# A change to a kernel

A Trainium2 kernel in raw Bass. Each change is traced through the code before it is run; then its result is given, and at the end why.

## The inputs

From the reference program:

~~~python
D_MODEL = 1024
BATCH = 1
SEQ = 256
DEPTH = 2
GDN_HEADS = 8
GDN_DK = 128
GDN_DV = 128
GDN_QK = GDN_HEADS * GDN_DK
GDN_WIDTH = GDN_HEADS * GDN_DV
GDN_CONV_CH = 2 * GDN_QK + GDN_WIDTH
CONV_WIDTH = 5
CHUNK = 64
DIFF_HEADS = 8
DIFF_DH = 64
DIFF_DV = 2 * DIFF_DH
DIFF_QK = DIFF_HEADS * 2 * DIFF_DH
DIFF_WIDTH = DIFF_HEADS * DIFF_DV
Q_BLOCK = 128
ROPE_THETA = 500000.0
ROPE_DIM = DIFF_DH // 4
EPS = 1e-6
_SEG = (GDN_QK, GDN_QK, GDN_WIDTH, 4 * GDN_HEADS, GDN_WIDTH,
        DIFF_QK, DIFF_QK, DIFF_WIDTH, DIFF_WIDTH, D_MODEL, D_MODEL)
N_IN = sum(_SEG)
SPLIT_IDX = tuple(sum(_SEG[:i + 1]) for i in range(len(_SEG) - 1))
DEPTH_2 = 1
MIX_WIDTH = D_MODEL
POOL_WIDTH = MIX_WIDTH // 2
POOL_WINDOWS = (2, 4, 8, 16)
N_POOL_GROUPS = len(POOL_WINDOWS)
POOL_GROUP_DIM = POOL_WIDTH // N_POOL_GROUPS
ATTN_WIDTH = MIX_WIDTH - POOL_WIDTH
HEAD_DIM = 64
N_ATTN_HEADS = ATTN_WIDTH // HEAD_DIM
DILATED_BRANCHES = ((128, 1), (512, 4), (2048, 16))
ATTN_BLOCK = 128
def setup_inputs(seed=0):
    out = dict(first_inputs(seed))
    for name, value in second_inputs(seed + 1).items():
        if name != "x":
            out[name + "_2"] = value
    return out
def setup_inputs(seed=0):
    import zlib
    import numpy as np
    out = dict(_drawn_inputs(seed))
    spreads = {}
    factors = {'diff_subln_w': 3.834,
     'b_router_2': 2.678,
     'b_gate_up_2': 8.0,
     'b_down_2': 8.0,
     'g_ple_2': 7.592}
    for name, (base, spread) in spreads.items():
        noise = np.random.default_rng([zlib.crc32(name.encode()), seed]).standard_normal(out[name].shape)
        drawn = base * np.exp(spread * noise) if base else spread * noise
        out[name] = __import__('jax').numpy.asarray(drawn.astype(out[name].dtype))
    for name, factor in factors.items():
        out[name] = (out[name] * factor).astype(out[name].dtype)
    return out
~~~

## The kernel

This version passes the check below. Parts that the changes do not touch are left out, as marked.

~~~python
import math
from contextlib import ExitStack
import numpy as np
import concourse.bass as bass
from concourse import mybir
F32 = mybir.dt.float32
I32 = mybir.dt.int32
ALU = mybir.AluOpType
ACT = mybir.ActivationFunctionType
AXX = mybir.AxisListType.X
P = 128
S = 256
NT = S // P
D = 1024
KC = D // P
DEPTH = 2
H = 8
PAIRS = 4
NB = 512
CH = 3 * D
CB = CH // P
TAPS = 5
# ... lines 23 to 28 left out
BASE = 16
LOW, TOP = 4, 3
EPS = 1e-6
NE = 32
# ... lines 33 to 40 left out
DIFF_SCALE = 64 ** -0.5
C_ID, C_TRI, C_STRICT, C_IOTA, C_LVL = 0, 128, 384, 512, 640
C_M16 = C_LVL + TOP * 2 * P
C_BLK = C_M16 + 2 * P
# ... lines 45 to 51 stand in the diff
    j = np.arange(P)[:, None]
# ... lines 53 to 93 left out
def block_kernel(nc, a, out):
    ctx = ExitStack()
    with ctx:
# ... lines 97 to 99 left out
        def s(name):
            if name not in sems:
                sems[name] = ctx.enter_context(nc.semaphore(name))
            return sems[name]
# ... lines 104 to 110 stand in the diff
        def await_once(eng, signal):
            for name, signals in ONCE.items():
                if signal in signals:
                    eng.wait_ge(s(name), signals.index(signal) + 1)
# ... lines 115 to 119 left out
            def do(self, ins):
                self.n += 1
                ins.then_inc(self.sem, 1)
            def fence(self, but=0):
                self.eng.wait_ge(self.sem, self.base + self.n - but)
            def link(self, ins):
                self.do(ins)
                self.fence()
# ... lines 128 to 140 left out
        hT = sb("hT", [P, KC, S])
        c_main = sb("c_main_sb", [P, C_N])
        ident = c_main[:, C_ID:C_ID + P]
# ... lines 144 to 153 left out
        ones = sb("ones", [P, P])
        vec = sb("vec", [P, V_N])
        conv_wT = sb("conv_wT", [P, DEPTH * TAPS * CB])
        small = sb("small", [P, 64])
# ... lines 158 to 163 stand in the diff
        sinb = sb("sinb", [P, NT, ROPE_HALF])
        wab = sb("wab", [P, DEPTH * KC * 4 * H])
        ab = sb("ab", [P, 4, NT, H])
# ... lines 167 to 174 left out
        rel = sb("rel", [33, H])
        pos_i = sb("pos_i", [P, NT], I32)
        scratch = nc.dram_tensor("bias_scratch", (H, P, NB), F32).ap()
        rows_scratch = nc.dram_tensor("rows_scratch", (2 * H * 4, P), F32).ap()
        region = sb("region", [P, 19552 + KC * NB])
        def view(at, n):
            return region[:, at:at + n]
        qb, kb, vb = (view(n * NT * D, NT * D).rearrange("p (t c) -> p t c", t=NT) for n in range(3))
# ... lines 183 to 189 left out
        mT = view(6144, KC * S).rearrange("p (k t) -> p k t", k=KC)
        W0 = 12384
        def wk(n, k=1):
            return view(W0 + int(n * NB), int(k * NB))
# ... lines 194 to 200 left out
        def qkv_unit(u):
            return conv_b[:, 2 * u:2 * u + 2, PAD:PAD + S]
# ... lines 203 to 216 left out
        Lc, Uc = (wk(10 + n).rearrange("p (d k c) -> p d k c", d=2, c=BASE) for n in range(2))
# ... lines 218 to 223 stand in the diff
        T, V = units(T_f), units(V_f)
# ... lines 225 to 232 left out
        mz, zc = wk(19), wk(20)
        mg = [wk(n) for n in (4, 5, 12, 13)]
        z2 = view(0, 4096).rearrange("p (s t c) -> p s t c", s=4, t=NT)
        xn2 = view(4096, 2048).rearrange("p (t c) -> p t c", t=NT)
# ... lines 237 to 239 left out
        count = view(11264, 512)
# ... lines 241 to 247 stand in the diff
        h2 = view(0, 2048).rearrange("p (t c) -> p t c", t=NT)
# ... lines 249 to 252 left out
        gm, uc, sg, ysb = (view(4608 + n * NB, NB) for n in range(4))
# ... lines 254 to 260 left out
        logits, m_gt, m_eq, msk, gates, pre0, pre1, ranks = (te(8128 + 64 * n) for n in range(8))
# ... lines 262 to 267 left out
        brow = view(9568, 32)
        b_down = view(9600, 1024)
        grow = view(6144, 1024)
        ptok = view(11648, 512).rearrange("p (t c) -> p t c", t=NT)
        pT = view(12160, 512).rearrange("p (k t) -> p k t", k=2)
        pl = [view(12672 + n * NB, NB) for n in range(4)]
        xn3 = view(14720, 2048).rearrange("p (t c) -> p t c", t=NT)
        grow_l = view(16768, 1024)
        pb = [ctx.enter_context(nc.psum_tensor(f"bank{n}", [P, NB], F32)) for n in range(8)]
        block = ctx.enter_context(nc.Block())
        LAYER_TILES, seen = [], [0] * SLOTS
        for pos in range(26):
# ... lines 280 to 300 left out
        def tile_read(l, pos):
# ... lines 302 to 307 left out
            if pos < 24:
# ... lines 309 to 315 stand in the diff
                sp.dma_start(dst, src, **kw).then_inc(s(name), 16)
# ... lines 317 to 324 stand in the diff
                load(wab[:, l * 256:(l + 1) * 256].rearrange("p (k n) -> p k n", k=KC),
                     a["w_in"][l, :, AB:AB + 4 * H].rearrange(lay, p=P), "const_in")
                for off, n, src in ((R_GDN, P, a["gdn_norm_w"][l:l + 1, :]), (R_SUB, P, a["diff_subln_w"][l:l + 1, :]),
# ... lines 328 to 330 left out
                    load(rows[:, l * R_N + off:l * R_N + off + n], src.broadcast_to([P, n]), "const_in")
# ... lines 332 to 337 stand in the diff
                load(dst, src, f"w_in_slot{slot}")
                read[slot] = reader
            for l in range(DEPTH):
                for pos in range(26):
                    slot = LAYER_TILES[pos][0]
                    load_tile(slot_w(slot), tile_src(l, pos).rearrange(lay, p=P), slot, tile_read(l, pos))
                    if pos == 4:
                        sp.wait_ge(s("gpT_sb"), l + 1)
                        load(rows_scratch, gpT, "rows_stored")
                        sp.wait_ge(s("rows_stored"), 16 * (l + 1))
# ... lines 348 to 355 stand in the diff
                          ("z2_ps", 2 * (n + 1)))
# ... lines 357 to 360 left out
            sp.wait_ge(s("x_added"), 4 * DEPTH)
# ... lines 362 to 371 stand in the diff
            def bias_rows_in(row):
# ... lines 373 to 415 left out
            sp.wait_ge(s("stored"), 16 * NT)
        @block.tensor
        def _(pe):
            def w_wait(l, pos):
# ... lines 420 to 431 stand in the diff
                for k in range(n_k):
                    mm = pe.matmul(dst, lhs(k), w(k), start=(k == 0), stop=(k == n_k - 1))
                return mm
            def blk(ap):
                return lambda t, k: ap[:, t, k * P:(k + 1) * P]
# ... lines 437 to 439 left out
            for l in range(DEPTH):
                last = pe.transpose(pb[1][:, l * P:l * P + TAPS * CB], wk(0)[0:TAPS * CB, (1 + l) * P:(2 + l) * P],
                                    ident[0:TAPS * CB, 0:TAPS * CB])
            last.then_inc(once("vec_ps"), 1)
# ... lines 444 to 451 stand in the diff
                mm.then_inc(s("ab_ps"), 1)
                for u in range(12):
                    if u % 2 == 0:
                        w = w_wait(l, u // 2)
                    if u >= 4:
                        pe.wait_ge(s("qkv_sb"), l * 12 + u - 3)
                    for b in range(2):
# ... lines 459 to 464 stand in the diff
                            g_d = ab[:, 2 + d, :, :].rearrange("p t h -> p (t h)")
# ... lines 466 to 649 left out
                for g in range(2):
# ... lines 651 to 655 left out
                    for kind in range(2):
                        w = w_wait(l, 18 + 4 * g + kind)
                        src = (yaT, ybT)[kind]
                        for t in range(NT):
                            if g == 1:
# ... lines 661 to 682 stand in the diff
                    slot = MIX_SLOTS[u // 2]
                    pe.wait_ge(s(f"w_in_slot{slot}"), 16 * LOADED[slot])
                if u >= 4:
                    pe.wait_ge(s("z2_sb_act" if t == 0 else "z2_sb_dve"), (u - 4) // 2 + 1)
# ... lines 687 to 738 left out
            mm.then_inc(once("boutT_ps"), 1)
            await_once(pe, "boutT")
            for u in range(4):
                t, slot = u // 2, MIX_SLOTS[4 + u % 2]
# ... lines 743 to 750 stand in the diff
            mm.then_inc(once("logits_ps"), 1)
            await_once(pe, "mask_sb")
# ... lines 753 to 776 left out
            def combine():
                for hf in range(2):
                    for t in range(NT):
                        mm = pe.matmul(pb[4 + 2 * t + hf][:, :], CT[hf * 64:(hf + 1) * 64, t, :], ysb[hf * 64:(hf + 1) * 64, :],
# ... lines 781 to 786 stand in the diff
            pe.wait_ge(s("rounds_known"), 1)
            rounds = pe.value_load(rounds_i[0:1, 0:1], min_val=1, max_val=ROUNDS)
            n_items = pe.snap(rounds * NE)
            with pe.Fori(0, n_items) as i:
# ... lines 791 to 822 left out
                for j in range(2):
# ... lines 824 to 828 left out
                                           start=(j == 0 and c == 0), stop=(j == 1 and c == 3))
# ... lines 830 to 844 stand in the diff
                for g in range(2):
                    if t == 0:
                        pe.wait_ge(s(f"w_in_slot{g}"), 16 * (LOADED[g] + 1 + n_items))
                    product(pb[2 * g + t][:, :], lambda k: hT[:, k, t * P:(t + 1) * P], lambda k: slot_w(g)[:, k, :]).then_inc(s("ple_ps"), 1)
# ... lines 849 to 851 left out
        def _(act):
            me = Steps(act, "act_steps")
# ... lines 854 to 866 stand in the diff
                    if added:
                        act.wait_ge(s(added), 2 * (t + 1))
                    steps.do(act.activation(junk[:, t, :], x[:, t, :], ACT.Square, accum_out=ss[:, t:t + 1]))
                steps.fence()
                ss_rstd(steps)
# ... lines 872 to 889 left out
            for t in range(NT):
# ... lines 891 to 902 stand in the diff
                in_layer.do(act.activation(ab_t[:, 1], ab_t[:, 1], ACT.Ln, bias=one1))
                in_layer.do(act.activation(ab[:, 0:2], ab[:, 0:2], ACT.Exp, scale=-1.0))
                act.activation(ea[:, :, :], rows[:, l * R_N + R_ALOG:l * R_N + R_ALOG + 16].rearrange("p (d h) -> p d h", d=2),
                               ACT.Exp).then_inc(s("ab_exp"), 1)
# ... lines 907 to 916 left out
                def unit_rnorms(i):
# ... lines 918 to 920 left out
                    act.activation(qk_rn[i % 2], pb[6 + i % 2][:, :], ACT.Ln, bias=eps).then_inc(s("qk_ln"), 1)
                    act.wait_ge(s("qk_ln"), l * 8 + i + 1)
                    act.activation(qk_rn[i % 2], qk_rn[i % 2], ACT.Exp, scale=-0.5).then_inc(s("qk_rn"), 1)
                def decay_exp(n):
# ... lines 925 to 932 stand in the diff
# ... lines 933 to 936 left out
                act.activation(gend[:, :], gend[:, :], ACT.Exp).then_inc(s("gcum_sb"), 1)
                for n in range(4):
                    decay_exp(n)
# ... lines 940 to 946 stand in the diff
# ... lines 947 to 1036 left out
                def gate_exps(g, t):
# ... lines 1038 to 1044 left out
                    for m in range(2):
                        last = act.activation(mg[2 * t + m], mg[2 * t + m], ACT.Exp, scale=-1.0)
                    last.then_inc(s("merge_exp"), 1)
                gate_exps(0, 0)
                copies16(4 * l + 1, lambda k: (yaT[:, k, :], 1.0))
                copies16(4 * l + 2, lambda k: (ybT[:, k, :], 1.0))
# ... lines 1051 to 1076 stand in the diff
            await_once(act, "pmix_ps")
            for g in range(4):
                last = act.activation(mixT[:, g, :], pb[2 + g // 2][:, (g % 2) * S:(g % 2 + 1) * S], ACT.Copy,
                                      scale=vec[:, V_POOL + g:V_POOL + g + 1])
# ... lines 1081 to 1087 left out
            for i in range(PAIRS):
# ... lines 1089 to 1099 left out
                for m in range(2):
                    last = act.activation(aT2[:, 4 * m:4 * m + 4, :], units(pb[3 + m][:, :]), ACT.Copy)
                last.then_inc(s("at_pT"), 1)
# ... lines 1103 to 1110 stand in the diff
            last.then_inc(once("gate_exp"), 1)
            await_once(act, "gatesT_ps")
            act.activation(gatesT[0:NE, :], pb[2][0:NE, 0:2 * P], ACT.Copy).then_inc(once("gatesT"), 1)
# ... lines 1114 to 1124 left out
            with act.Fori(0, n_items) as i:
                act.wait_ge(s("g_clamped"), i + 1)
                act.activation(sg, gm, ACT.Sigmoid, scale=1.702).then_inc(s("sig"), 1)
                gathered(i + 2)
                turned(i + 2)
# ... lines 1130 to 1139 stand in the diff
                me.link(act.activation(rstd[:, t:t + 1], ss[:, t:t + 1], ACT.Ln, bias=eps, scale=1.0 / D))
                act.activation(rstd[:, t:t + 1], rstd[:, t:t + 1], ACT.Exp, scale=-0.5).then_inc(s("rstd"), 1)
            for u in range(4):
                act.wait_ge(s("ple_low"), u + 1)
# ... lines 1144 to 1150 left out
        def _(dve):
            me = Steps(dve, "dve_steps")
            in_layer = Steps(dve, "dve_layer_steps")
            in_conv = Steps(dve, "dve_conv_steps")
# ... lines 1155 to 1176 stand in the diff
            me.fence()
            me.link(dve.memset(one1, 1.0))
            dve.wait_ge(s("const_in"), 16 * NCONST)
            me.link(dve.tensor_copy(cosb[:, :, 0:1], pos_i[:, :].unsqueeze(2)))
            dve.tensor_scalar(ones[:, 0:1], ones[:, 0:1], 1.0, None, ALU.mult).then_inc(once("ones_set"), 1)
# ... lines 1182 to 1196 left out
            dve.tensor_scalar(sinb[:, :, :], sinb[:, :, :], 1.0, None, ALU.mult).then_inc(once("angles"), 1)
# ... lines 1198 to 1204 left out
            dve.tensor_scalar(lam_s, lam_s, 1.0, None, ALU.mult).then_inc(once("lam_sums"), 1)
            await_once(dve, "lam_exp")
            lam2 = lam_s.rearrange("p (l a) -> p l a", a=2)
            me.link(dve.tensor_tensor(neg_lam.unsqueeze(2), lam2[:, :, 1:2], lam2[:, :, 0:1], ALU.subtract))
# ... lines 1209 to 1220 stand in the diff
                z = ab[:, 2:4]
# ... lines 1222 to 1228 left out
                in_layer.link(dve.tensor_tensor(ab_t[:, 0], ab_t[:, 0], ab_t[:, 1], ALU.add))
# ... lines 1230 to 1235 stand in the diff
                        dve.wait_ge(s("silu_sb"), l * 12 + u - 1)
                    for j in range(TAPS):
                        for m in range(2):
                            b = 2 * u + m
                            src, dst = conv_b[:, b, j:j + S], conv_o[u % 2][:, m * S:(m + 1) * S]
# ... lines 1241 to 1251 left out
                def silu_unit(u):
# ... lines 1253 to 1260 stand in the diff
                        dve.wait_ge(s("gcum_ps"), l + 1)
# ... lines 1262 to 1443 left out
                def z_clamp(n):
# ... lines 1445 to 1451 stand in the diff
                        ins = dve.tensor_tensor(conv_b[:, (m + 1) * H + n, PAD:PAD + S], mz[:, m * S:(m + 1) * S], zc[:, m * S:(m + 1) * S], ALU.mult)
# ... lines 1453 to 1497 left out
                def gate_clamp(g, t):
# ... lines 1499 to 1506 stand in the diff
                    for m in range(2):
                        in_layer.do(dve.tensor_tensor(mg[2 * t + m], mg[2 * t + m], pb[2 * m + t][:, :], ALU.mult))
                    in_layer.fence()
                    dve.tensor_tensor(qb[:, t, g * NB:(g + 1) * NB], mg[2 * t], mg[2 * t + 1], ALU.add).then_inc(s("merged"), 1)
# ... lines 1511 to 1516 left out
                for t in range(NT):
# ... lines 1518 to 1538 stand in the diff
                    dve.wait_ge(s("at_pT_ps"), n - 1)
# ... lines 1540 to 1566 left out
            for u in range(4):
                dve.wait_ge(s("xm_ps"), u + 1)
                xs = x[:, u // 2, (u % 2) * NB:(u % 2 + 1) * NB]
# ... lines 1570 to 1585 stand in the diff
            dve.tensor_scalar(rt[:, 0:2].unsqueeze(2), top8[:, :, 0:1], -1.0, None, ALU.mult).then_inc(once("top_neg"), 1)
# ... lines 1587 to 1593 left out
            for sh in (1, 2, 4, 8, 16):
                r2.do(dve.tensor_copy(dst[:, :, 0:sh], src[:, :, 0:sh]))
                r2.link(dve.tensor_tensor(dst[:, :, sh:NE], src[:, :, sh:NE], src[:, :, 0:NE - sh], ALU.add))
                src, dst = dst, (pre1 if dst is pre0 else pre0)
            for t in range(NT):
# ... lines 1599 to 1604 stand in the diff
            r2.link(dve.tensor_reduce(rt[:, 6:8], gates, AXX, ALU.add))
# ... lines 1606 to 1649 left out
            for u in range(4):
# ... lines 1651 to 1667 stand in the diff
                if u < 3:
# ... lines 1669 to 1714 left out
~~~

## The check

Each version is built for the chip and then run in the instruction-level simulator with its race detector on. The run must end, and the outputs must be finite and agree with the reference within bounds. A version can fail by a data race, a semaphore race, a deadlock, NaN or inf, wrong values, a read of memory that it has not written, or a refusal by the build. The simulator fills memory that was never written with NaN and refuses most reads of bytes that still belong to an earlier tile.

## Change 1, to the kernel above

~~~diff
--- before.py
+++ after.py
@@ -45,7 +45,7 @@
 C_ID16 = C_BLK + P
 C_MISC = C_ID16 + BASE
 C_N = C_MISC + 12
-V_NORM, V_MIX, V_FFN, V_PLE, V_POOL, V_N = 0, 16, 24, 32, 40, 44
+V_NORM, V_MIX, V_FFN, V_PLE, V_FIN, V_POOL, V_N = 0, 16, 24, 32, 40, 48, 52
 V_BANK = (0, 0, 1)
 GATE_BANKS = ((4, 6), (5, 7))
 def shape_constants():
@@ -104,7 +104,7 @@
         ONCE = {
             "pe_once": ("vec_ps", "pool_ps", "pmix_ps", "boutT_ps", "logits_ps", "rank_ps", "gatesT_ps", "pT_ps"),
             "act_once": ("sincos", "vec_sb", "lam_exp", "pooled", "pmixed", "boutT", "gate_exp", "gatesT", "pT_sb"),
-            "dve_once": ("ones_set", "angles", "lam_sums", "top_neg", "mask_sb", "gates_sb"),
+            "dve_once": ("ones_set", "angles", "lam_sums", "mix_gain", "top_neg", "mask_sb", "gates_sb"),
         }
         def once(signal):
             return next(s(name) for name, signals in ONCE.items() if signal in signals)
@@ -158,6 +158,7 @@
         eps, one1, ss, rstd = small[:, 0:1], small[:, 1:2], small[:, 4:6], small[:, 6:8]
         st_o, rs_o = small[:, 8:10], small[:, 10:12]
         mx, nmx, ssum, rsum = small[:, 12:16], small[:, 16:20], small[:, 20:24], small[:, 24:28]
+        rstd2, r12 = small[:, 38:40], small[:, 40:42]
         lam_s, neg_lam = small[:, 28:32], small[:, 32:34]
         st_d, rs_d = small[:, 34:36], small[:, 36:38]
         cosb = sb("cosb", [P, NT, ROPE_HALF])
@@ -218,6 +219,9 @@
         Bc = [wk(n).rearrange("p (d k c) -> p d k c", d=2, c=BASE) for n in (12, 20)]
         tc = wk(21).rearrange("p (d k c) -> p d k c", d=2, c=BASE)
         gp, gpT = wk(15)[:, 0:64], wk(15)[0:64, 64:64 + P]
+        rr_in, rr = wk(16, 0.5).rearrange("p (t c) -> p t c", t=NT), wk(16.5, 0.5)
+        bucket = wk(13)[0:33, :]
+        bias_at = [17, 18, 19, 20, 21, 10, 11, 12]
         Us_f = [wk(n) for n in range(2)]
         Us = [units(f) for f in Us_f]
         T_f, V_f = wk(2), wk(3)
@@ -241,7 +245,6 @@
         wpool = view(11776, 512).rearrange("p (g c) -> p g c", g=4)
         bout = view(12288, 1024)
         bias2 = view(13312, 4096)
-        bucket = view(17920, NB)[0:33, :]
         qkT2 = view(17920, 512)
         aT2 = units(view(18432, 1024))
         p2 = [view(4096 + n * 1024, 1024) for n in range(2)]
@@ -309,7 +312,7 @@
                 return "merge_ps1", l * 8 + pos - 15
             return "xo_ps", l * 4 + pos - 21
         lay = "(k p) n -> p k n"
-        NCONST = 7 + DEPTH * 7 + 2
+        NCONST = 8 + DEPTH * 7 + 2
         @block.sync
         def _(sp):
             def load(dst, src, name, **kw):
@@ -317,8 +320,9 @@
             load(c_main[:, :], a["c_main"], "const_in")
             load(x[:, :, :], a["x"][0].rearrange("(t p) c -> p t c", p=P), "const_in")
             load(wk(0)[V_NORM:V_MIX, 0:P], a["norm_w"].rearrange("l (k p) -> (l k) p", p=P), "const_in")
-            for row, name in ((V_MIX, "g_mix_2"), (V_FFN, "g_ffn_2"), (V_PLE, "g_ple_2")):
-                load(wk(0)[row:row + 8, 0:P], a[name].rearrange("l (k p) -> (l k) p", p=P), "const_in")
+            for row, name in ((V_MIX, "g_mix_2"), (V_FFN, "g_ffn_2"), (V_PLE, "g_ple_2"), (V_FIN, "final_norm_w")):
+                src = a[name] if name != "final_norm_w" else a[name].rearrange("(l n) -> l n", l=1)
+                load(wk(0)[row:row + 8, 0:P], src.rearrange("l (k p) -> (l k) p", p=P), "const_in")
             load(wk(0)[V_POOL:V_N, 0:P], a["pool_scale_2"].rearrange("l (k p) -> (l k) p", p=P), "const_in")
             for l in range(DEPTH):
                 load(wk(0)[0:TAPS * CB, (1 + l) * P:(2 + l) * P], a["conv_w"][l].rearrange("w (b p) -> (w b) p", p=P), "const_in")
@@ -332,6 +336,7 @@
             load(rel[0:32, :], a["rel_bias_2"], "const_in")
             load(pos_i[:, :], a["positions"][0].rearrange("(t p) -> p t", p=P), "const_in", allow_slow_non_contiguous=True)
             read = {}
+            load(bucket, a["c_bucket"], "bucket_in")
             def load_tile(dst, src, slot, reader):
                 if slot in read:
                     sp.wait_ge(s(read[slot][0]), read[slot][1])
@@ -348,8 +353,12 @@
                         for rows_of, dst, name in ((0, E_all, "g_rows_in"), (4 * H, LT_all, "b_rows_in")):
                             load(dst.rearrange("p h u c -> p (h u c)"),
                                  rows_scratch[rows_of:rows_of + 4 * H, :].rearrange("(o r) c -> o (r c)", o=1).broadcast_to([P, 4 * H * P]), name)
+                    if l == 0 and pos == 6:
+                        sp.wait_ge(s("bias_rows"), H)
+                        for h0, h1 in ((0, 5), (5, H)):
+                            load(scratch[h0:h1].rearrange("h p n -> p h n"),
+                                 wk(bias_at[h0], h1 - h0).rearrange("p (h n) -> p h n", n=NB), "bias_stored")
             sp.wait_ge(s("z_gated"), 8 * DEPTH)
-            load(bucket, a["c_bucket"], "bucket_in")
             load(grow_l, a["final_norm_w"].rearrange("(o n) -> o n", o=1).broadcast_to([P, D]), "fnorm_in")
             for n in range(4):
                 load_tile(slot_w(MIX_SLOTS[n]), a["w_in_2"][0, :, n * NB:(n + 1) * NB].rearrange(lay, p=P), MIX_SLOTS[n],
@@ -362,10 +371,8 @@
             load(band, a["c_band"].rearrange("(t p) (g c) -> p t g c", p=P, g=4), "mix_in")
             load(count.rearrange("p (t c) -> p t c", t=NT), a["c_count"].rearrange("(t p) c -> p t c", p=P), "mix_in")
             load(wpool, a["w_pool_2"][0].rearrange("g p c -> p g c"), "mix_in")
-            sp.wait_ge(s("bias_rows"), H)
-            load(scratch.rearrange("h p n -> p h n"), view(0, H * NB).rearrange("p (h n) -> p h n", h=H), "bias_stored")
-            sp.wait_ge(s("bias_stored"), 16)
-            sp.wait_ge(s("normed"), 2 * DEPTH + 2)
+            sp.wait_ge(s("bias_stored"), 32)
+            sp.wait_ge(s("x_final"), NT)
             for t in range(NT):
                 src = bass.AP(scratch.tensor, 255 - t * P, [[NB - 1, P], [P * NB, H], [1, S]])
                 load(bias2.rearrange("p (h t k) -> p h t k", h=H, t=NT)[:, :, t, :], src, "mix_in")
@@ -420,12 +427,15 @@
                 slot, k = LAYER_TILES[pos]
                 pe.wait_ge(s(f"w_in_slot{slot}"), 16 * (l * PER_LAYER[slot] + k + 1))
                 return slot_w(slot)
-            def transpose16(src, n):
-                for kp in range(4):
-                    for kk in range(2):
-                        for t in range(NT):
-                            last = pe.transpose(pb[kp][:, (2 * kk + t) * P:(2 * kk + t + 1) * P], src(t, 2 * kp + kk), ident)
-                    last.then_inc(s("tr_ps"), 1)
+            def transpose16(src, n, ready=None, bank=0):
+                for t in range(NT):
+                    if ready:
+                        pe.wait_ge(s(ready[0]), ready[1] + t * ready[2])
+                    for kp in range(4):
+                        for kk in range(2):
+                            last = pe.transpose(pb[bank + kp][:, (2 * kk + t) * P:(2 * kk + t + 1) * P], src(t, 2 * kp + kk), ident)
+                        if t == NT - 1:
+                            last.then_inc(s("tr_ps"), 1)
                 pe.wait_ge(s("tr_act"), 2 * (n + 1))
                 pe.wait_ge(s("tr_dve"), 2 * (n + 1))
             def product(dst, lhs, w, n_k=KC):
@@ -444,8 +454,7 @@
             await_once(pe, "vec_sb")
             for l in range(DEPTH):
                 hb = l * H
-                pe.wait_ge(s("normed"), 2 * (l + 1))
-                transpose16(blk(kb), 4 * l)
+                transpose16(blk(x), 4 * l, ("x_added", 4 * l - 2, 2) if l > 0 else None, 4)
                 for t in range(NT):
                     mm = product(pb[6][:, t * 32:(t + 1) * 32], lambda k: hT[:, k, t * P:(t + 1) * P],
                                  lambda k: wab[:, l * 256 + k * 32:l * 256 + (k + 1) * 32])
@@ -459,6 +468,18 @@
                         c = (2 * (u % 2) + b) * P
                         mm = product(pb[u % 4][:, b * S:(b + 1) * S], lambda k: w[:, k, c:c + P], lambda k: hT[:, k, :])
                     mm.then_inc(s("qkv_ps"), 1)
+                    if u == 0:
+                        pe.wait_ge(s("rr_in"), NT * (l + 1))
+                        for t in range(NT):
+                            mm = pe.matmul(pb[4][:, t * P:(t + 1) * P], rr_in[:, t, :], ident, start=True, stop=True)
+                        mm.then_inc(s("rr_ps"), 1)
+                    elif l == 0 and u in (6, 7):
+                        pe.wait_ge(s("bucket_in"), 16)
+                        for h in range(4 * (u - 6), 4 * (u - 5)):
+                            if h >= 2:
+                                pe.wait_ge(s("bias_rows"), h - 1)
+                            pe.matmul(pb[(4, 7)[h % 2]][:, :], rel[:, h:h + 1].broadcast_to([33, P]), bucket,
+                                      start=True, stop=True).then_inc(s("bias_ps"), 1)
                     if u == 1:
                         pe.wait_ge(s("g_sb"), l + 1)
                         for d in range(2):
@@ -661,22 +682,12 @@
                                 pe.wait_ge(s("merged"), 4 * l + 1 + t)
                             product(pb[2 * kind + t][:, :], lambda k: src[:, k, t * P:(t + 1) * P],
                                     lambda k: w[:, k, :]).then_inc(s(f"merge_ps{t}"), 1)
-                pe.wait_ge(s("merged"), 4 * (l + 1))
-                transpose16(blk(qb), 4 * l + 3)
+                transpose16(blk(qb), 4 * l + 3, ("merged", 4 * l + 3, 1), 4)
                 for u in range(4):
                     t, g = divmod(u, 2)
                     w = w_wait(l, 24 + g)
-                    product(pb[4 + u][:, :], lambda k: mT[:, k, t * P:(t + 1) * P], lambda k: w[:, k, :]).then_inc(s("xo_ps"), 1)
-                pe.wait_ge(s("x_added"), 4 * (l + 1))
-            pe.wait_ge(s("bucket_in"), 16)
-            for h in range(H):
-                if h >= 4:
-                    pe.wait_ge(s("bias_rows"), h - 3)
-                pe.matmul(pb[4 + h % 4][:, :], rel[:, h:h + 1].broadcast_to([33, P]), bucket[0:33, :],
-                          start=True, stop=True).then_inc(s("bias_ps"), 1)
-            pe.wait_ge(s("normed"), 2 * DEPTH + 4)
-            transpose16(blk(xn2), 8)
-            pe.wait_ge(s("bias_rows"), H)
+                    product(pb[u][:, :], lambda k: mT[:, k, t * P:(t + 1) * P], lambda k: w[:, k, :]).then_inc(s("xo_ps"), 1)
+            transpose16(blk(x), 8, ("x_added", 4 * DEPTH - 2, 2), 4)
             for u in range(8):
                 t = u % 2
                 if t == 0:
@@ -743,8 +754,7 @@
                 if t == 0:
                     pe.wait_ge(s(f"w_in_slot{slot}"), 16 * LOADED[slot])
                 product(pb[4 + u][:, :], lambda k: mixT[:, k, t * P:(t + 1) * P], lambda k: slot_w(slot)[:, k, :]).then_inc(s("xm_ps"), 1)
-            pe.wait_ge(s("normed"), 2 * DEPTH + 6)
-            transpose16(blk(h2), 9)
+            transpose16(blk(x), 9, ("x_mixed", 2, 2))
             pe.wait_ge(s("ffn_in"), 16 * 3)
             for t in range(NT):
                 mm = product(pb[0][:, t * NE:(t + 1) * NE], lambda k: hT[:, k, t * P:(t + 1) * P], lambda k: wr[:, k, :])
@@ -781,6 +791,7 @@
                                        start=False, stop=False, skip_group_check=True)
                 mm.then_inc(s("combined"), 1)
             pe.wait_ge(s("onehot"), 1)
+            pe.wait_ge(s("h2_sb"), NT)
             gather()
             pe.wait_ge(s("X_sb"), 1)
             turn_gathered()
@@ -830,15 +841,13 @@
                     mm.then_inc(s("y_ps" if j == 1 else "w_used4"), 1)
             pe.wait_ge(s("y_sb"), n_items + 1)
             combine()
-            pe.wait_ge(s("x_moe"), 4)
             pe.wait_ge(s("ple_in"), 16 * 2)
             for t in range(NT):
                 for k in range(2):
-                    mm = pe.transpose(pb[4][:, k * S + t * P:k * S + (t + 1) * P], ptok[:, t, k * P:(k + 1) * P], ident)
+                    mm = pe.transpose(pb[3][:, k * S + t * P:k * S + (t + 1) * P], ptok[:, t, k * P:(k + 1) * P], ident)
             mm.then_inc(once("pT_ps"), 1)
-            pe.wait_ge(s("normed"), 2 * DEPTH + 8)
-            transpose16(blk(xn3), 10)
             await_once(pe, "pT_sb")
+            transpose16(blk(x), 10, ("x_moe", 2, 2))
             pe.wait_ge(s("w_in_slot2"), 16 * (LOADED[2] + 1 + n_items))
             wp = slot_mem(2)[:, 0:2048].rearrange("p (k n) -> p k n", k=2)
             for t in range(NT):
@@ -854,13 +863,13 @@
             in_layer = Steps(act, "act_layer_steps")
             in_head = Steps(act, "act_head_steps")
             in_merge = Steps(act, "act_merge_steps")
-            def copies16(n, scale):
+            def copies16(n, scale, bank=0):
                 for j, kp in enumerate((0, 2)):
                     act.wait_ge(s("tr_ps"), 4 * n + kp + 1)
                     for kk in range(2):
                         k = 2 * kp + kk
                         dst, sc = scale(k)
-                        last = act.activation(dst, pb[kp][:, kk * S:(kk + 1) * S], ACT.Copy, scale=sc)
+                        last = act.activation(dst, pb[bank + kp][:, kk * S:(kk + 1) * S], ACT.Copy, scale=sc)
                     last.then_inc(s("tr_act"), 1)
             def row_rstd(steps, junk, added=None):
                 for t in range(NT):
@@ -891,12 +900,14 @@
                 square_sum(t)
             for l in range(DEPTH):
                 hb = l * H
+                copies16(4 * l, lambda k: (hT[:, k, :], vec[:, l * KC + V_NORM + k:l * KC + V_NORM + k + 1]), 4)
                 in_layer.fence()
                 ss_rstd(in_layer)
-                copies16(4 * l, lambda k: (hT[:, k, :], vec[:, l * KC + V_NORM + k:l * KC + V_NORM + k + 1]))
                 act.wait_ge(s("ab_ps"), l + 1)
+                act.wait_ge(s("rstd"), l + 1)
                 for t in range(NT):
-                    last = act.activation(ab[:, :, t, :], pb[6][:, t * 32:(t + 1) * 32].rearrange("p (c h) -> p c h", c=4), ACT.Copy)
+                    last = act.activation(ab[:, :, t, :], pb[6][:, t * 32:(t + 1) * 32].rearrange("p (c h) -> p c h", c=4),
+                                          ACT.Copy, scale=rstd[:, t:t + 1])
                 last.then_inc(s("ab_sb"), 1)
                 act.wait_ge(s("ab_neg"), l + 1)
                 in_layer.link(act.activation(ab_t[:, 1], ab_t[:, 1], ACT.Exp))
@@ -925,8 +936,10 @@
                     act.wait_ge(s("gd_diff"), hb + n + 1)
                     act.activation(E_all[:, n], E_all[:, n], ACT.Exp).then_inc(s("gd_ex"), 1)
                 for u in range(12):
-                    act.wait_ge(s("qkv_ps"), l * 12 + u + 1)
-                    act.activation(qkv_unit(u), pb[u % 4][:, :].rearrange("p (b c) -> p b c", b=2), ACT.Copy).then_inc(s("qkv_sb"), 1)
+                    if l == 0 and u in (7, 8):
+                        for h in range(4 * (u - 7), 4 * (u - 6)):
+                            act.wait_ge(s("bias_ps"), h + 1)
+                            act.activation(wk(bias_at[h]), pb[(4, 7)[h % 2]][:, :], ACT.Copy).then_inc(s("bias_rows"), 1)
                     if u > 0:
                         sigmoid_unit(u - 1)
                 unit_squares(0)
@@ -940,7 +953,8 @@
                 for u in range(12):
                     act.wait_ge(s("seg_ps"), l * 12 + u + 1)
                     dst = (qb, kb, vb)[u // 4]
-                    act.activation(dst[:, u % 2, (u // 2 % 2) * NB:(u // 2 % 2 + 1) * NB], pb[u % 4][:, :], ACT.Copy).then_inc(s("seg_sb"), 1)
+                    act.activation(dst[:, u % 2, (u // 2 % 2) * NB:(u // 2 % 2 + 1) * NB], pb[u % 4][:, :], ACT.Copy,
+                                   scale=rstd[:, u % 2:u % 2 + 1]).then_inc(s("seg_sb"), 1)
                     if u in (0, 1, 2, 4):
                         first = 6 if u == 4 else 2 * u
                         for i in (first, first + 1):
@@ -1051,26 +1065,27 @@
                 gate_exps(0, 1)
                 for t in range(NT):
                     gate_exps(1, t)
-                copies16(4 * l + 3, lambda k: (mT[:, k, :], 1.0))
+                copies16(4 * l + 3, lambda k: (mT[:, k, :], 1.0), 4)
                 for t in range(NT):
                     act.wait_ge(s("x_added"), 4 * l + 2 * (t + 1))
                     square_sum(t)
             me.start(0)
-            def bias_copies(hs):
-                for h in hs:
-                    act.wait_ge(s("bias_ps"), h + 1)
-                    act.activation(view(h * NB, NB), pb[4 + h % 4][:, :], ACT.Copy).then_inc(s("bias_rows"), 1)
+            await_once(act, "mix_gain")
+            copies16(8, lambda k: (hT[:, k, :], vec[:, V_MIX + k:V_MIX + k + 1]), 4)
             in_layer.fence()
             ss_rstd(me)
-            bias_copies(range(4))
-            act.wait_ge(s("normed"), 2 * DEPTH + 2)
-            row_rstd(me, xn2)
-            bias_copies(range(4, H))
-            copies16(8, lambda k: (hT[:, k, :], vec[:, V_MIX + k:V_MIX + k + 1]))
-            act.wait_ge(s("bias_stored"), 16)
+            act.wait_ge(s("x_final"), NT)
+            for t in range(NT):
+                me.do(act.activation(xn2[:, t, :], x[:, t, :], ACT.Square, accum_out=ss[:, t:t + 1]))
+            me.fence()
+            me.link(act.activation(rstd2, ss, ACT.Ln, bias=eps, scale=1.0 / D))
+            me.link(act.activation(rstd2, rstd2, ACT.Exp, scale=-0.5))
+            for t in range(NT):
+                act.activation(r12[:, t:t + 1], rstd2[:, t:t + 1], ACT.Copy, scale=rstd[:, t:t + 1]).then_inc(s("r12"), 1)
+            act.wait_ge(s("r12"), NT)
             for u in range(0, 8, 2):
                 act.wait_ge(s("z2_ps"), u + 1)
-                act.activation(z2[:, u // 2, 0, :], pb[4 + u % 4][:, :], ACT.Copy).then_inc(s("z2_sb_act"), 1)
+                act.activation(z2[:, u // 2, 0, :], pb[4 + u % 4][:, :], ACT.Copy, scale=r12[:, 0:1]).then_inc(s("z2_sb_act"), 1)
             await_once(act, "pool_ps")
             act.activation(pooledT[:, 0:NB], pb[0][:, :], ACT.Copy)
             act.activation(pooledT[:, NB:2 * NB], pb[1][:, :], ACT.Copy).then_inc(once("pooled"), 1)
@@ -1103,8 +1118,8 @@
             await_once(act, "boutT_ps")
             act.activation(mixT[:, 4:6, :], pb[0][:, :].rearrange("p (k t) -> p k t", k=2), ACT.Copy)
             act.activation(mixT[:, 6:8, :], pb[1][:, :].rearrange("p (k t) -> p k t", k=2), ACT.Copy).then_inc(once("boutT"), 1)
+            copies16(9, lambda k: (hT[:, k, :], vec[:, V_FFN + k:V_FFN + k + 1]))
             row_rstd(me, h2, "x_mixed")
-            copies16(9, lambda k: (hT[:, k, :], 1.0))
             await_once(act, "top_neg")
             for t in range(NT):
                 last = act.activation(gates[:, t, :], logits[:, t, :], ACT.Exp, bias=rt[:, t:t + 1])
@@ -1130,10 +1145,10 @@
                 act.wait_ge(s("y_ps"), i + 1)
                 act.activation(ysb, pb[2][:, :], ACT.Copy).then_inc(s("y_sb"), 1)
             act.preload_act_table_set("natural_log_exp_and_others")
+            await_once(act, "pT_ps")
+            act.activation(pT, pb[3][:, :].rearrange("p (k t) -> p k t", k=2), ACT.Copy).then_inc(once("pT_sb"), 1)
+            copies16(10, lambda k: (hT[:, k, :], vec[:, V_PLE + k:V_PLE + k + 1]))
             row_rstd(me, xn3, "x_moe")
-            await_once(act, "pT_ps")
-            act.activation(pT, pb[4][:, :].rearrange("p (k t) -> p k t", k=2), ACT.Copy).then_inc(once("pT_sb"), 1)
-            copies16(10, lambda k: (hT[:, k, :], vec[:, V_PLE + k:V_PLE + k + 1]))
             def last_rstd(t):
                 act.wait_ge(s("x_ple"), 2 * (t + 1))
                 me.link(act.activation(xn3[:, t, :], x[:, t, :], ACT.Square, accum_out=ss[:, t:t + 1]))
@@ -1155,22 +1170,18 @@
             in_diff = Steps(dve, "dve_diff_steps")
             in_dil = Steps(dve, "dve_dil_steps")
             in_moe = Steps(dve, "dve_moe_steps")
-            def copies16(n, scale):
+            def copies16(n, scale, bank=0):
                 for kp in (1, 3):
                     dve.wait_ge(s("tr_ps"), 4 * n + kp + 1)
                     for kk in range(2):
                         dst, sc = scale(2 * kp + kk)
-                        src = pb[kp][:, kk * S:(kk + 1) * S]
+                        src = pb[bank + kp][:, kk * S:(kk + 1) * S]
                         last = dve.tensor_copy(dst, src) if sc is None else dve.tensor_scalar(dst, src, sc, None, ALU.mult)
                     last.then_inc(s("tr_dve"), 1)
-            def normed(dst, n, row=None):
-                dve.wait_ge(s("rstd"), n + 1)
+            def normed(dst, n, row, signal):
+                dve.wait_ge(s("rstd"), n)
                 for t in range(NT):
-                    if row is None:
-                        ins = dve.tensor_scalar(dst[:, t, :], x[:, t, :], rstd[:, t:t + 1], None, ALU.mult)
-                    else:
-                        ins = dve.scalar_tensor_tensor(dst[:, t, :], x[:, t, :], rstd[:, t:t + 1], row, ALU.mult, ALU.mult)
-                    ins.then_inc(s("normed"), 1)
+                    dve.scalar_tensor_tensor(dst[:, t, :], x[:, t, :], rstd[:, t:t + 1], row, ALU.mult, ALU.mult).then_inc(s(signal), 1)
             me.do(dve.memset(small[:, :], EPS))
             me.do(dve.memset(ones[:, :], 1.0))
             me.do(dve.memset(rel[32:33, :], 1.0))
@@ -1209,12 +1220,15 @@
             me.link(dve.tensor_tensor(neg_lam, neg_lam, lam_init, ALU.subtract))
             await_once(dve, "sincos")
             await_once(dve, "vec_sb")
+            dve.tensor_tensor(vec[:, V_MIX:V_MIX + KC], vec[:, V_MIX:V_MIX + KC], vec[:, V_FIN:V_FIN + KC], ALU.mult).then_inc(once("mix_gain"), 1)
             me.link(dve.memset(conv_b[:, :, 0:PAD], 0.0))
             me.link(dve.memset(conv_b[:, :, PAD + S:XC], 0.0))
             for l in range(DEPTH):
                 hb = l * H
-                normed(kb, l)
-                copies16(4 * l, lambda k: (hT[:, k, :], vec[:, l * KC + V_NORM + k:l * KC + V_NORM + k + 1]))
+                copies16(4 * l, lambda k: (hT[:, k, :], vec[:, l * KC + V_NORM + k:l * KC + V_NORM + k + 1]), 4)
+                dve.wait_ge(s("rstd"), l + 1)
+                for t in range(NT):
+                    dve.tensor_scalar(rr_in[:, t, :], ones[:, :], rstd[:, t:t + 1], None, ALU.mult).then_inc(s("rr_in"), 1)
                 in_layer.do(dve.memset(conv_b[:, 0:H, 0:PAD], 0.0))
                 in_layer.do(dve.memset(conv_b[:, 0:H, PAD + S:XC], 0.0))
                 dve.wait_ge(s("ab_sb"), l + 1)
@@ -1230,6 +1244,10 @@
                 in_layer.do(dve.reciprocal(ab[:, 0:2], ab[:, 0:2]))
                 in_layer.link(dve.tensor_scalar(ab_t[:, 0], ab_t[:, 0], -1.0, None, ALU.mult))
                 dve.tensor_tensor(z, ab_t[:, 0], ea[:, :, :].unsqueeze(2).broadcast_to([P, 2, NT, H]), ALU.mult).then_inc(s("g_sb"), 1)
+                def scale_unit(u):
+                    dve.wait_ge(s("qkv_ps"), l * 12 + u + 1)
+                    dve.tensor_tensor(qkv_unit(u), pb[u % 4][:, :].rearrange("p (b c) -> p b c", b=2),
+                                      rr.unsqueeze(1).broadcast_to([P, 2, S]), ALU.mult).then_inc(s("qkv_sb"), 1)
                 def conv_unit(u):
                     dve.wait_ge(s("qkv_sb"), l * 12 + u + 1)
                     if u >= 2:
@@ -1253,8 +1271,13 @@
                     dve.wait_ge(s("sgm_sb"), l * 12 + u + 1)
                     dve.tensor_tensor(qkv_unit(u), conv_o[u % 2].rearrange("p (b c) -> p b c", b=2),
                                       sgm[u % 2].rearrange("p (b c) -> p b c", b=2), ALU.mult).then_inc(s("silu_sb"), 1)
+                dve.wait_ge(s("rr_ps"), l + 1)
+                in_layer.link(dve.tensor_copy(rr, pb[4][:, 0:S]))
+                scale_unit(0)
                 for u in range(12):
                     conv_unit(u)
+                    if u < 11:
+                        scale_unit(u + 1)
                     if u > 0:
                         silu_unit(u - 1)
                     if u == 2:
@@ -1445,7 +1468,7 @@
                     dve.wait_ge(s("z_ps"), hb + n + 1)
                     if hb + n > 0:
                         dve.wait_ge(s("z_sb"), hb + n)
-                    dve.tensor_scalar(zc, pb[3][:, :], -40.0, None, ALU.max).then_inc(s("z_low"), 1)
+                    dve.tensor_scalar(zc, pb[3][:, :], rstd[:, n % 2:n % 2 + 1], -40.0, ALU.mult, ALU.max).then_inc(s("z_low"), 1)
                 def z_silu(n):
                     dve.wait_ge(s("z_exp"), hb + n + 1)
                     for m in range(2):
@@ -1499,8 +1522,8 @@
                     dve.wait_ge(s(f"merge_ps{t}"), l * 8 + 4 * g + 2)
                     if g == 1:
                         dve.wait_ge(s("merged"), 4 * l + t + 1)
-                    dve.tensor_scalar(mg[2 * t], pb[GATE_BANKS[0][t]][:, :], -40.0, None, ALU.max)
-                    dve.tensor_scalar(mg[2 * t + 1], pb[GATE_BANKS[1][t]][:, :], -40.0, None, ALU.max).then_inc(s("gates_low"), 1)
+                    dve.tensor_scalar(mg[2 * t], pb[GATE_BANKS[0][t]][:, :], rstd[:, t:t + 1], -40.0, ALU.mult, ALU.max)
+                    dve.tensor_scalar(mg[2 * t + 1], pb[GATE_BANKS[1][t]][:, :], rstd[:, t:t + 1], -40.0, ALU.mult, ALU.max).then_inc(s("gates_low"), 1)
                 def gate_merge(g, t):
                     dve.wait_ge(s(f"merge_ps{t}"), l * 8 + 4 * g + 4)
                     dve.wait_ge(s("merge_exp"), 4 * l + 2 * g + t + 1)
@@ -1518,21 +1541,20 @@
                     gate_clamp(1, t)
                 for t in range(NT):
                     gate_merge(1, t)
-                copies16(4 * l + 3, lambda k: (mT[:, k, :], None))
+                copies16(4 * l + 3, lambda k: (mT[:, k, :], None), 4)
                 for u in range(4):
                     dve.wait_ge(s("xo_ps"), 4 * l + u + 1)
                     xs = x[:, u // 2, (u % 2) * NB:(u % 2 + 1) * NB]
-                    dve.tensor_tensor(xs, xs, pb[4 + u][:, :], ALU.add).then_inc(s("x_added"), 1)
+                    dve.tensor_tensor(xs, xs, pb[u][:, :], ALU.add).then_inc(s("x_added"), 1)
                 dve.wait_ge(s("x_added"), 4 * (l + 1))
             dve.wait_ge(s("fnorm_in"), 16)
-            normed(x, 2, grow_l)
-            dve.wait_ge(s("normed"), 2 * DEPTH + 2)
-            normed(xn2, 3)
-            copies16(8, lambda k: (hT[:, k, :], vec[:, V_MIX + k:V_MIX + k + 1]))
-            dve.wait_ge(s("bias_stored"), 16)
+            await_once(dve, "mix_gain")
+            copies16(8, lambda k: (hT[:, k, :], vec[:, V_MIX + k:V_MIX + k + 1]), 4)
+            normed(x, DEPTH + 1, grow_l, "x_final")
+            dve.wait_ge(s("r12"), NT)
             for u in range(1, 8, 2):
                 dve.wait_ge(s("z2_ps"), u + 1)
-                dve.tensor_copy(z2[:, u // 2, 1, :], pb[4 + u % 4][:, :]).then_inc(s("z2_sb_dve"), 1)
+                dve.tensor_scalar(z2[:, u // 2, 1, :], pb[4 + u % 4][:, :], r12[:, 1:2], None, ALU.mult).then_inc(s("z2_sb_dve"), 1)
             def pair_bias(i):
                 n, p = DEPTH * H + i, p2[i % 2]
                 if i >= 2:
@@ -1570,16 +1592,15 @@
                 dve.tensor_tensor(xs, xs, pb[4 + u][:, :], ALU.add).then_inc(s("x_mixed"), 1)
             dve.wait_ge(s("x_mixed"), 4)
             dve.wait_ge(s("g_ffn_in"), 16)
-            normed(h2, 4, grow)
-            copies16(9, lambda k: (hT[:, k, :], None))
+            copies16(9, lambda k: (hT[:, k, :], vec[:, V_FFN + k:V_FFN + k + 1]))
             dve.memset(CT, 0.0)
-            dve.wait_ge(s("normed"), 2 * DEPTH + 6)
-            dve.memset(ysb, 0.0).then_inc(s("y_sb"), 1)
             dve.wait_ge(s("ffn_in"), 16 * 3)
             r2 = Steps(dve, "dve_router_steps")
             await_once(dve, "logits_ps")
-            r2.link(dve.tensor_tensor(logits, pb[0][:, 0:2 * NE].rearrange("p (t e) -> p t e", t=NT),
-                                      brow.unsqueeze(1).broadcast_to([P, NT, NE]), ALU.add))
+            dve.wait_ge(s("rstd"), DEPTH + 2)
+            for t in range(NT):
+                r2.do(dve.scalar_tensor_tensor(logits[:, t, :], pb[0][:, t * NE:(t + 1) * NE], rstd[:, t:t + 1], brow, ALU.mult, ALU.add))
+            r2.fence()
             for t in range(NT):
                 r2.do(dve.max(top8[:, t, :], logits[:, t, :]))
             r2.fence()
@@ -1599,6 +1620,9 @@
                 r2.do(dve.scalar_tensor_tensor(msk[:, t, :], src[:, t, :], rt[:, 4 + t:5 + t], m_eq[:, t, :], ALU.is_le, ALU.mult))
             r2.fence()
             dve.tensor_tensor(msk, msk, m_gt, ALU.add).then_inc(once("mask_sb"), 1)
+            normed(h2, DEPTH + 2, grow, "h2_sb")
+            dve.wait_ge(s("h2_sb"), NT)
+            dve.memset(ysb, 0.0).then_inc(s("y_sb"), 1)
             await_once(dve, "mask_sb")
             await_once(dve, "gate_exp")
             r2.link(dve.tensor_tensor(gates, gates, msk, ALU.mult))
@@ -1651,17 +1675,18 @@
                 xs = x[:, u // 2, (u % 2) * NB:(u % 2 + 1) * NB]
                 dve.tensor_tensor(xs, xs, pb[4 + u][:, :], ALU.add).then_inc(s("x_moe"), 1)
             dve.wait_ge(s("x_moe"), 4)
-            normed(xn3, 5)
             copies16(10, lambda k: (hT[:, k, :], vec[:, V_PLE + k:V_PLE + k + 1]))
             r3 = Steps(dve, "dve_ple_steps")
             def gate_low(u):
                 dve.wait_ge(s("ple_ps"), 2 * u + 1)
-                dve.tensor_scalar(pl[u], pb[u // 2 + 2 * (u % 2)][:, :], -40.0, None, ALU.max).then_inc(s("ple_low"), 1)
+                t = u // 2
+                dve.tensor_scalar(pl[u], pb[t + 2 * (u % 2)][:, :], rstd[:, t:t + 1], -40.0, ALU.mult, ALU.max).then_inc(s("ple_low"), 1)
             def last_norm(t):
                 dve.wait_ge(s("x_ple"), 2 * (t + 1))
-                dve.wait_ge(s("rstd"), 7 + t)
+                dve.wait_ge(s("rstd"), DEPTH + 4 + t)
                 dve.scalar_tensor_tensor(x[:, t, :], x[:, t, :], rstd[:, t:t + 1], grow_l, ALU.mult, ALU.mult).then_inc(s("y_final"), 1)
             dve.wait_ge(s("ple_in"), 16 * 2)
+            dve.wait_ge(s("rstd"), DEPTH + 3)
             gate_low(0)
             for u in range(4):
                 t, g = divmod(u, 2)
~~~

### Trace

1. Hunks, in order.
- `V_N` 44 to 52, with new rows `V_FIN` 40..47 and `V_POOL` 48..51. `ONCE` gains "mix_gain". `small` gains `rstd2` 38:40 and `r12` 40:42.
- Views: `rr_in`/`rr` in wk(16), `bucket` in wk(13), `bias_at` = 17..21, 10..12.
- SP: `NCONST` +1, one more const row load, early `bucket_in`, a bias store at l=0 pos 6 in two DMAs, waits `bias_stored` 32 and `x_final`.
- PE: `transpose16` with t outermost and a bank base, fed raw `x`; `rr_ps` and bias matmuls in banks 4 and 7; xo in banks 0..3; pT in bank 3.
- ACT: `rstd` as scale, bias copies at u=7,8, the `r12` chain, reordered `copies16`.
- DVE: `scale_unit`, `rr` copy, clamps with two scalars, `normed` reduced to two uses, renumbered `rstd` waits, no `bias_stored` wait.

2. Constants. Old const loads outside the layers: c_main, x, norm_w, three gains, pool = 7; now 8, plus 14 and 2. `NCONST` matches. "mix_gain" follows "lam_sums" in both the tuple and DVE's order, so the wait value is 4. `V_MIX` gains are multiplied in place before ACT's `await_once(act, "mix_gain")`.

3. `rstd` counts. ss_rstd gives 1 and 2 for the layers, 3 for mix, 4 for FFN, 5 for PLE, then last_rstd gives 6 and 7. The waits are `l + 1`, DEPTH+1=3, DEPTH+2=4, DEPTH+3=5 and DEPTH+4+t=6,7. All agree.

4. Values. `rr_in` row k is rstd[k] in every column; against `ident` the product gives rstd[n] on each partition, the token axis of qkv. Seg copies store to `dst[:, u % 2]` and scale by `rstd[:, u%2]`. For mix, hT is x·g_mix·g_fin and z2 is scaled by rstd2·rstd, which equals the double norm. Is z unit n token tile n%2? The product lines are left out; the token-major `rows` gains for the gated outputs are consistent with it.

5. Transposes, l=1. t=0 waits `x_added` 4-2=2, t=1 waits 4. Banks 4..7 were freed by copies16(4l+3), since PE waits `tr_act` and `tr_dve`. qkv u=0 into bank 0 comes after `x_added` 4, so the reads of `pb[u]` are over. For mT, `merged` 4l+3 is g=1,t=0; DVE issues both gate_clamp(1,t) before that merge, and DVE is a strict FIFO. Closed.

6. Deadlock at u=6,7? PE at u=6 issues h=0,1, then h=2 needs `bias_rows` 1. ACT supplies that at u=7 after sigmoid_unit(5), which needs conv 5, i.e. qkv_sb 6, from qkv_ps 6, already issued. At u=7, h=4 needs 3 (ACT u=7), h=5 needs 4, and h=6 needs 5 (ACT u=8, after sigmoid 6, which needs scale_unit(6) and qkv_ps 7, issued). SP's `bias_rows` 8 wait comes after tile pos 6 is issued, while PE's qkv needs pos 0..5. No cycle.

7. Bank 4: `rr` is copied before scale_unit(0), and PE at u=6 has waited `qkv_sb` 3. That orders the h=0 write after the read. h>=2 waits on the ACT copy of h-2, which used the same bank.

8. Final norm of x in place: DVE runs copies16(8), which waits for all transposes of x, and `rstd` 3, which follows ACT's squares. bias2 (13312..17408) overlaps grow_l (16768..17792); SP waits `x_final` 2, so the reader of grow_l is done.

9. Operands: `tensor_scalar` takes a pointer scalar and an immediate, one PSUM tensor input; scale_unit reads one PSUM and one SBUF input. Legal.

10. The bias store. Old code read `view(0, H * NB)` and, before z2 overwrote it, both ACT and DVE ran `wait_ge(s("bias_stored"), 16)`. Both waits are removed. The source is now wk(17..21) in one DMA and wk(10..12) in the other, at l=0 pos 6. Who waits for these reads to end? Only `sp.wait_ge(s("bias_stored"), 32)`, which stands after `sp.wait_ge(s("z_gated"), 8 * DEPTH)`, that is, after both layers' GDN and z stages.

11. Is wk(17..21) written in between? `mz, zc = wk(19), wk(20)`, and layer 0's z_clamp(0) runs `dve.tensor_scalar(zc, pb[3][:, :], ...)` with `z_ps` 1 as its printed gate (`hb + n` is 0, so no `z_sb` wait). wk(20) spans 12384+10240=22624..23135, the source of head 3 in the first DMA. `Lc, Uc` are wk(10), wk(11), `Bc` is wk(12) and wk(20), `tc` wk(21); their writers are left out.

12. Could another semaphore close it? z_ps is gated by PE's w_in_slot for later tiles, whose DMAs SP issues after the store. The Trainium skill's DMA page says completion is not FIFO per issuing engine: a later DMA's full count says nothing of an earlier DMA's other engines. SP takes no wait on `bias_stored` before issuing them. `bias_rows` orders only the copies before the DMA. Since the old file's ACT and DVE waits were the removed ones, and a hidden wait for 16 on the two-DMA count is not shown, nothing printed orders the DMA's read before DVE's write of zc.

13. Remaining. pT in bank 3 follows `y_sb`; copies into bank 3 by transpose16(10) follow `pT_sb`. The gather waits `h2_sb` 2. Early bucket in wk(13): its other users are partly left out.

14. Weighing: arithmetic, counts and bank reuse hold. The one open place is a DMA reading wk(17..21) and wk(10..12) while DVE may write `zc` in layer 0 with no `bias_stored` wait. In time the transfer probably ends long before, so values would be right, but the accesses are unordered and a race detector should report them. The doubt is whether the detector takes one queue's order as completion order. Forecast: a data race.

Verdict before the run: it fails with a data race (chance of passing: 35 in 100).

### Result

The version passed the check. It also gave the right result on a Trainium2 chip.

## Why change 1 passed

A near version failed with a data race:

~~~text
PsumBankConflict: PSUM bank conflict (core 0): DVE READ(bank1) and the earlier PE WRITE(bank1) both use PSUM bank 1, partitions 0-31, and nothing orders them: the earlier instruction is PE instruction #1118 and engine DVE is only synchronized with PE instructions through #1114.
Prior Instruction I-1762 :  PE Matmult out=[dt.float32@bank1_set+256:[[512, 128], [1, 128]]] in=[dt.float32@c_main_sb_set:[[1820, 128], [1, 128]], dt.float32@region_set+384:[[23648, 128], [1, 128]]] start_tensor_calc=True stop_tensor_calc=True is_transpose=True tile_size=(128, 128) tile_position=(0, 0) 
[cut]
~~~

From that version to this one (the hunks that bear on the fault; 6 others are left out):

~~~diff
--- before.py
+++ after.py
@@ -428,5 +428,5 @@
                 pe.wait_ge(s(f"w_in_slot{slot}"), 16 * (l * PER_LAYER[slot] + k + 1))
                 return slot_w(slot)
-            def transpose16(src, n, ready=None):
+            def transpose16(src, n, ready=None, bank=0):
                 for t in range(NT):
                     if ready:
@@ -434,5 +434,5 @@
                     for kp in range(4):
                         for kk in range(2):
-                            last = pe.transpose(pb[kp][:, (2 * kk + t) * P:(2 * kk + t + 1) * P], src(t, 2 * kp + kk), ident)
+                            last = pe.transpose(pb[bank + kp][:, (2 * kk + t) * P:(2 * kk + t + 1) * P], src(t, 2 * kp + kk), ident)
                         if t == NT - 1:
                             last.then_inc(s("tr_ps"), 1)
@@ -683,10 +683,10 @@
                             product(pb[2 * kind + t][:, :], lambda k: src[:, k, t * P:(t + 1) * P],
                                     lambda k: w[:, k, :]).then_inc(s(f"merge_ps{t}"), 1)
-                transpose16(blk(qb), 4 * l + 3, ("merged", 4 * l + 3, 1))
+                transpose16(blk(qb), 4 * l + 3, ("merged", 4 * l + 3, 1), 4)
                 for u in range(4):
                     t, g = divmod(u, 2)
                     w = w_wait(l, 24 + g)
-                    product(pb[4 + u][:, :], lambda k: mT[:, k, t * P:(t + 1) * P], lambda k: w[:, k, :]).then_inc(s("xo_ps"), 1)
-            transpose16(blk(x), 8, ("x_added", 4 * DEPTH - 2, 2))
+                    product(pb[u][:, :], lambda k: mT[:, k, t * P:(t + 1) * P], lambda k: w[:, k, :]).then_inc(s("xo_ps"), 1)
+            transpose16(blk(x), 8, ("x_added", 4 * DEPTH - 2, 2), 4)
             for u in range(8):
                 t = u % 2
@@ -864,5 +864,5 @@
             in_head = Steps(act, "act_head_steps")
             in_merge = Steps(act, "act_merge_steps")
-            def copies16(n, scale):
+            def copies16(n, scale, bank=0):
                 for j, kp in enumerate((0, 2)):
                     act.wait_ge(s("tr_ps"), 4 * n + kp + 1)
@@ -870,5 +870,5 @@
                         k = 2 * kp + kk
                         dst, sc = scale(k)
-                        last = act.activation(dst, pb[kp][:, kk * S:(kk + 1) * S], ACT.Copy, scale=sc)
+                        last = act.activation(dst, pb[bank + kp][:, kk * S:(kk + 1) * S], ACT.Copy, scale=sc)
                     last.then_inc(s("tr_act"), 1)
             def row_rstd(steps, junk, added=None):
@@ -1066,5 +1066,5 @@
                 for t in range(NT):
                     gate_exps(1, t)
-                copies16(4 * l + 3, lambda k: (mT[:, k, :], 1.0))
+                copies16(4 * l + 3, lambda k: (mT[:, k, :], 1.0), 4)
                 for t in range(NT):
                     act.wait_ge(s("x_added"), 4 * l + 2 * (t + 1))
@@ -1171,10 +1171,10 @@
             in_dil = Steps(dve, "dve_dil_steps")
             in_moe = Steps(dve, "dve_moe_steps")
-            def copies16(n, scale):
+            def copies16(n, scale, bank=0):
                 for kp in (1, 3):
                     dve.wait_ge(s("tr_ps"), 4 * n + kp + 1)
                     for kk in range(2):
                         dst, sc = scale(2 * kp + kk)
-                        src = pb[kp][:, kk * S:(kk + 1) * S]
+                        src = pb[bank + kp][:, kk * S:(kk + 1) * S]
                         last = dve.tensor_copy(dst, src) if sc is None else dve.tensor_scalar(dst, src, sc, None, ALU.mult)
                     last.then_inc(s("tr_dve"), 1)
@@ -1542,13 +1542,13 @@
                 for t in range(NT):
                     gate_merge(1, t)
-                copies16(4 * l + 3, lambda k: (mT[:, k, :], None))
+                copies16(4 * l + 3, lambda k: (mT[:, k, :], None), 4)
                 for u in range(4):
                     dve.wait_ge(s("xo_ps"), 4 * l + u + 1)
                     xs = x[:, u // 2, (u % 2) * NB:(u % 2 + 1) * NB]
-                    dve.tensor_tensor(xs, xs, pb[4 + u][:, :], ALU.add).then_inc(s("x_added"), 1)
+                    dve.tensor_tensor(xs, xs, pb[u][:, :], ALU.add).then_inc(s("x_added"), 1)
                 dve.wait_ge(s("x_added"), 4 * (l + 1))
             dve.wait_ge(s("fnorm_in"), 16)
             await_once(dve, "mix_gain")
-            copies16(8, lambda k: (hT[:, k, :], vec[:, V_MIX + k:V_MIX + k + 1]))
+            copies16(8, lambda k: (hT[:, k, :], vec[:, V_MIX + k:V_MIX + k + 1]), 4)
             normed(x, DEPTH + 1, grow_l, "x_final")
             dve.wait_ge(s("r12"), NT)
~~~

The tightest place is the early start of the transposes of `qb`. `transpose16(blk(qb), 4 * l + 3, ("merged", 4 * l + 3, 1), 4)` starts token tile 0 at `merged` 4l+3, the increment of `gate_merge(1, 0)`. DVE then still has to run `gate_merge(1, 1)`, which reads `pb[2 * m + t]`, banks 1 and 3.

The near version wrote those transposes to banks 0..3. Its message names bank 1+256 and region+384: t=0, kp=1, kk=1 of `qb`. That is the fourth transpose, matching #1118 after #1114. The DVE read is likely `gate_merge(1, 1)`; the message does not name that instruction.

The base 4 moves them to banks 4..7. The last DVE reads there are `gate_clamp(1, 0)` and `gate_clamp(1, 1)`, queued before the merge that signals, and the ScalarE/VectorE queues are strict FIFO by the PSUM page. The output products moved to `pb[u]`; PE issues them after waiting on `tr_dve`, and DVE's `copies16(4 * l + 3, ..., 4)` stands behind `gate_merge(1, 1)`.

The deciding rule is in the message and the PSUM page: two engines on one bank and quadrant need an order, whatever the columns.

The trace in hindsight. Step 12 went wrong. It took "completion is not FIFO per issuing engine" to mean that no later DMA can vouch for the bias store. The DMA page's example is a later k = 1 DMA. The same page says each increment lands after every earlier write of that SDMA engine, and that when a later descriptor of one queue completes, an earlier one has finished reading. The store has 128 partitions as its slowest dimension, and so have the weight tiles that follow it on SP, so both use 16 engines. A full count on such a tile covers the store's reads. Step 12 itself noted that `z_ps` sits behind later tiles, then discarded it. This explanation of the pass is likely; no message shows how the detector orders the pair.

Step 5 found the right line for the clamps but never checked `gate_merge(1, 1)` or the writes of the output products into `pb[u]`. No step visited `ysb`, which shares its start with `grow` at 6144; `dve.wait_ge(s("h2_sb"), NT)` before the memset protects it.

To carry over. When a wait is lowered so that transposes start after the first of two tiles, list every bank the other engine still reads for the second tile and check that the new writes avoid them. Before calling a DMA's source unprotected, check whether a later DMA of the same queue that uses all 16 engines is waited for.
